# A change to a kernel

A Trainium2 kernel in raw Bass for eight cores. Each change is traced through the code before it is run; then its result is given, and at the end why.

## The inputs

From the reference program:

~~~python
D_MODEL = 2048
BATCH = 8
SEQ = 2048
DEPTH = 1
DEC_BATCH = 8
DEC_SEQ = 64
PAST_LEN = 1024
CHUNK = 64
Q_BLOCK = 128
FOX_HEADS = 12
FOX_HEAD_DIM = 128
FOX_WIDTH = FOX_HEADS * FOX_HEAD_DIM
CONV_WIDTH = 1536
CONV_K = 3
MEM_TOKENS = 256
MEM_HEADS = 4
MEM_HEAD_DIM = 256
MEM_WIDTH = MEM_HEADS * MEM_HEAD_DIM
N_BRANCH = 3
LN_EPS = 1e-5
NEG_INF = -1e30
DN_ALPHA = (2 * DEPTH) ** 0.25
DN_BETA = (8 * DEPTH) ** -0.25
IN_SIZES = (FOX_WIDTH, FOX_WIDTH, FOX_WIDTH, FOX_HEADS, FOX_WIDTH,
            CONV_WIDTH, CONV_WIDTH, CONV_WIDTH, CONV_WIDTH, MEM_WIDTH, MEM_WIDTH)
IN_WIDTH = 4 * FOX_WIDTH + FOX_HEADS + 4 * CONV_WIDTH + 2 * MEM_WIDTH
kernel_name = "fox_shortconv_memxattn_gated_hybrid_step"
def setup_inputs(seed: int = 0) -> dict:
    key = jax.random.key(seed)
    ks = jax.random.split(key, 24)
    f32 = jnp.float32
    L = DEPTH
    def nrm(k, shape, scale):
        return jax.random.normal(k, shape, f32) * scale
    return {
        "x_prompt": nrm(ks[0], (BATCH, SEQ, D_MODEL), 1.0),
        "x_sample": nrm(ks[1], (DEC_BATCH, DEC_SEQ, D_MODEL), 1.0),
        "mem_prompt": nrm(ks[2], (BATCH, MEM_TOKENS, D_MODEL), 1.0),
        "cache_fox_k": nrm(ks[3], (L, DEC_BATCH, PAST_LEN, FOX_HEADS, FOX_HEAD_DIM), 1.0),
        "cache_fox_v": nrm(ks[4], (L, DEC_BATCH, PAST_LEN, FOX_HEADS, FOX_HEAD_DIM), 1.0),
        "cache_fox_logf": jax.nn.log_sigmoid(nrm(ks[5], (L, DEC_BATCH, PAST_LEN, FOX_HEADS), 1.0) + 3.0),
        "state_conv": nrm(ks[6], (L, DEC_BATCH, CONV_K - 1, CONV_WIDTH), 1.0),
        "cache_mem_k": nrm(ks[7], (L, DEC_BATCH, MEM_TOKENS, MEM_HEADS, MEM_HEAD_DIM), 1.0),
        "cache_mem_v": nrm(ks[8], (L, DEC_BATCH, MEM_TOKENS, MEM_HEADS, MEM_HEAD_DIM), 1.0),
        "w_in": nrm(ks[9], (L, D_MODEL, IN_WIDTH), D_MODEL ** -0.5),
        "fox_bf": jnp.linspace(1.0, 4.0, FOX_HEADS)[None, :] + nrm(ks[10], (L, FOX_HEADS), 0.1),
        "conv_w": nrm(ks[11], (L, CONV_K, CONV_WIDTH), CONV_K ** -0.5),
        "conv_b": nrm(ks[12], (L, CONV_WIDTH), 0.01),
        "w_mem_kv": nrm(ks[13], (L, D_MODEL, 2 * MEM_WIDTH), D_MODEL ** -0.5),
        "w_fox_out": nrm(ks[14], (L, FOX_WIDTH, D_MODEL), FOX_WIDTH ** -0.5 * DN_BETA),
        "w_conv_out": nrm(ks[15], (L, CONV_WIDTH, D_MODEL), CONV_WIDTH ** -0.5 * DN_BETA),
        "w_mem_out": nrm(ks[16], (L, MEM_WIDTH, D_MODEL), MEM_WIDTH ** -0.5 * DN_BETA),
        "w_merge": nrm(ks[17], (L, D_MODEL, N_BRANCH * D_MODEL), D_MODEL ** -0.5),
        "b_merge": nrm(ks[18], (L, N_BRANCH * D_MODEL), 0.01),
        "w_o": nrm(ks[19], (L, D_MODEL, D_MODEL), D_MODEL ** -0.5 * DN_BETA),
        "ln_g": 1.0 + nrm(ks[20], (L, D_MODEL), 0.01),
        "ln_b": nrm(ks[21], (L, D_MODEL), 0.01),
    }
~~~

## The kernel

This version passes the check below. Parts that the changes do not touch are left out, as marked.

~~~python
import collections
import heapq
import numpy as np
import ml_dtypes
import concourse.bass as bass
import concourse.mybir as mybir
from concourse.bass_utils import run_bass_kernel_spmd
F32 = mybir.dt.float32
BF16 = mybir.dt.bfloat16
ALU = mybir.AluOpType
AF = mybir.ActivationFunctionType
PE, ACT, DVE, POOL, SP = "pe", "act", "dve", "pool", "sp"
ENGS = [PE, ACT, DVE, POOL, SP]
class Res:
    __slots__ = ("name", "w", "r")
    def __init__(self, name=""):
        self.name = name
        self.w = None
        self.r = {}
# ... lines 20 to 34 left out
class Sched:
# ... lines 36 to 57 left out
    def add(self, eng, fn, reads=(), writes=(), dmasem=None):
        op = Op(eng, fn)
        op.dmasem = dmasem
        for r in reads:
            self._dep(op, r.w)
        for w in writes:
            self._dep(op, w.w)
            for rr in w.r.values():
                self._dep(op, rr)
        if dmasem is not None:
            dmasem.count += 16
        key = dmasem if dmasem is not None else eng
        for r in reads:
            r.r[key] = op
        for w in writes:
            w.w = op
            w.r = {}
        self.ops[eng].append(op)
        return op
    def emit(self, block, es):
# ... lines 78 to 84 left out
        esem = {e: es.enter_context(nc.semaphore("prog_" + e)) for e in [PE, ACT, DVE, POOL]}
        for d in self.dmasems:
            d.sem = es.enter_context(nc.semaphore("dma_" + d.name))
# ... lines 88 to 100 left out
                        engobj.wait_ge(key, v)
                        waited[key] = v
                ins = op.fn(engobj)
                if op.dmasem is not None:
                    ins.then_inc(op.dmasem.sem, 16)
                elif op.marked:
                    ins.then_inc(esem[e], 1)
            if e == SP:
                for d in self.dmasems:
                    if d.count > 0:
                        engobj.wait_ge(d.sem, d.count)
        @block.tensor
        def _(eng):
            run(PE, eng)
        @block.scalar
        def _(eng):
            run(ACT, eng)
        @block.vector
        def _(eng):
            run(DVE, eng)
        @block.gpsimd
        def _(eng):
            run(POOL, eng)
        @block.sync
        def _(eng):
# ... lines 126 to 131 stand in the diff
    return lambda e: e.matmul(out, lhsT=in_, rhs=ident, start=True, stop=True)
def DMA(out, in_, **kw):
    return lambda e: e.dma_start(out=out, in_=in_, **kw)
def ACTF(out, in_, func, bias=None, scale=None):
    kw = {}
    if bias is not None:
        kw["bias"] = bias
    if scale is not None:
        kw["scale"] = scale
    return lambda e: e.activation(out=out, in_=in_, func=func, **kw)
def COPY(out, in_):
    def f(e):
        if hasattr(e, "activation"):
            return e.activation(out=out, in_=in_, func=AF.Copy)
        return e.tensor_copy(out=out, in_=in_)
    return f
def TT(out, in0, in1, op):
    return lambda e: e.tensor_tensor(out=out, in0=in0, in1=in1, op=op)
def TS(out, in0, s1, op0, s2=None, op1=None):
    if op1 is None:
        return lambda e: e.tensor_scalar(out=out, in0=in0, scalar1=s1, scalar2=None, op0=op0)
    return lambda e: e.tensor_scalar(out=out, in0=in0, scalar1=s1, scalar2=s2, op0=op0, op1=op1)
def STT(out, in0, scalar, in1, op0, op1):
    return lambda e: e.scalar_tensor_tensor(out=out, in0=in0, scalar=scalar, in1=in1, op0=op0, op1=op1)
D = 2048
NP = 2048
NS = 64
NT = NP + NS
# ... lines 160 to 168 left out
NB = 352
TB = [(NB * i, NB) for i in range(6)]
LB = 5
# ... lines 172 to 188 left out
IN_SPECS = [
    ("xp", [NP, D], F32), ("xs", [NS, D], F32),
    *[(f"xT{i}", [128, 16, NB], F32) for i in range(6)],
# ... lines 192 to 198 left out
    ("identb", [128, 128], BF16), ("identf", [128, 128], F32), ("onesb", [128, 128], BF16),
# ... lines 200 to 202 left out
class Sb:
# ... lines 204 to 207 left out
    def at(self, off, name, shape, dt, res):
# ... lines 209 to 214 left out
        for (o, e, rl) in self.live:
            if o < off + nb and off < e:
                for r0 in rl:
# ... lines 218 to 220 left out
                    for rr in r0.r.values():
                        inh[("r", k)] = rr
# ... lines 223 to 231 left out
    def tile(self, name, shape, dt, res):
        nb = int(np.prod(shape[1:])) * mybir.dt.size(dt)
        nb = (nb + 63) // 64 * 64
        assert self.top + nb <= self.hi, f"region overflow at {name}: {self.top + nb} > {self.hi}"
        t = self.sb.at(self.top, name, shape, dt, res)
        self.top += nb
        return t
# ... lines 239 to 251 left out
        self.S = S
# ... lines 253 to 256 left out
    def pe(self, fn, ncols, reads, writes):
        self.S.add(PE, fn, reads=reads, writes=writes)
        c = max(ncols, 96) / 2.4 + 3.0
        self.tick(c)
        return c
# ... lines 262 to 276 left out
class Filler:
    def __init__(self):
        self.q = collections.deque()
        self.credit = 0.0
    def add(self, *gens):
        self.q.extend(gens)
# ... lines 283 to 302 left out
def build():
    nc = bass.Bass("TRN2", target_bir_lowering=False)
    I = {n: nc.dram_tensor(n, s, dt, kind="ExternalInput").ap() for (n, s, dt) in IN_SPECS}
    O = {n: nc.dram_tensor(n, s, F32, kind="ExternalOutput").ap() for (n, s) in OUT_SPECS}
# ... lines 307 to 316 left out
    SB = Sb(nc)
    S = Sched(nc)
    E = Em(S)
    bank = nc.alloc_psum_tensor("bank", [128, 8, 512], F32)
    banks = [bank[:, i, :] for i in range(8)]
    bankr = [Res(f"bank{i}") for i in range(8)]
    BK = list(zip(banks, bankr))
    C0 = Region(SB, SB_LO, SB_LO + 6144)
    r_const = Res("const")
    r_c2 = Res("const2")
    identb = C0.tile("identb", [128, 128], BF16, [r_const])
    identf = C0.tile("identf", [128, 128], F32, [r_const])
    onesb = C0.tile("onesb", [128, 128], BF16, [r_const])
    masknegb = C0.tile("masknegb", [128, 128], BF16, [r_const])
    nbf = C0.tile("nbf", [H, 1], F32, [r_const])
    ones1 = C0.tile("ones1", [128, 1], F32, [r_const])
    epsb = C0.tile("epsb", [128, 1], F32, [r_const])
    bm = C0.tile("bm", [128, 48], F32, [r_c2])
    cwT = C0.tile("cwT", [128, 3, 12], F32, [r_c2])
    cbT = C0.tile("cbT", [128, 12], F32, [r_c2])
    sconvT = C0.tile("sconvT", [128, 12, 2], F32, [r_c2])
# ... lines 338 to 348 left out
    r_xT = [[Res(f"xT{b}_{i}") for i in range(4)] for b in range(6)]
    d_xT = [[S.dmasem(f"xT{b}_{i}") for i in range(4)] for b in range(6)]
    xall = SB.at(XT0, "xT", [128, 6, 16, NB], BF16, [r for rs in r_xT for r in rs])
    xT = [xall[:, b, :, :] for b in range(6)]
# ... lines 353 to 391 left out
    def load_next(si):
# ... lines 393 to 398 left out
        dst = t[:, 0:nk, :] if nk else t[:].rearrange("p a b -> p (a b)")
        S.add(POOL, DMA(dst, src), writes=[r], dmasem=d)
# ... lines 401 to 407 left out
    def proj(key, tb, drain, free=False, rq=None):
        t0, n = TB[tb]
        w, rw = W(key)
        bk, rb = PJ.next()
        for k in range(16):
            yield E.pe(MM(bk[:, 0:n], w[:, k, :], xT[tb][:, k, 0:n], k == 0, k == 15), n,
                       [rw, r_xT[tb][k // 4]] + ([rq[k // 4]] if rq else []), [rb])
# ... lines 415 to 454 left out
    def silu(bk, rb, n, dst, rd, exp):
        if not exp:
            S.add(ACT, ACTF(dst, bk[:, 0:n], AF.Silu), reads=[rb], writes=[rd])
# ... lines 458 to 460 left out
        S.add(ACT, ACTF(e[:, 0:n], bk[:, 0:n], AF.Exp, scale=-1.0), reads=[rb], writes=[re])
        S.add(ACT, COPY(g[:, 0:n], bk[:, 0:n]), reads=[rb], writes=[rg])
        def s1():
            S.add(DVE, TS(e[:, 0:n], e[:, 0:n], EMAX, ALU.min, 1.0, ALU.add), reads=[re], writes=[re])
            E.later(0.9, s2)
        def s2():
            S.add(ACT, ACTF(e[:, 0:n], e[:, 0:n], AF.Ln), reads=[re], writes=[re])
            S.add(ACT, ACTF(e[:, 0:n], e[:, 0:n], AF.Exp, scale=-1.0), reads=[re], writes=[re])
            E.later(1.3, s3)
        def s3():
            S.add(DVE, TT(dst, g[:, 0:n], e[:, 0:n], ALU.mult), reads=[rg, re], writes=[rd])
        E.later(0.9, s1)
    def g_k(h, tb, raw=False):
        i = h % 2
        def drain(bk, rb, t0, n):
            t, r = kv32.next()
            S.add(ACT, COPY(t[:, 0:n], bk[:, 0:n]), reads=[rb], writes=[r])
            def f():
                S.add(SP, DMA(O["kT_o"][h, :, t0:t0 + n], t[:, 0:n]), reads=[r], dmasem=d_kv[id(r)])
                S.add(POOL, COPY(kT[i][:, t0:t0 + n], t[:, 0:n]), reads=[r], writes=[r_k[i][tb]])
            E.later(0.7, f)
        return drain if raw else proj(("K", h), tb, drain, tb == LB)
    def g_v(h, tb, raw=False):
        def drain(bk, rb, t0, n):
            t, r = kv32.next()
            S.add(ACT, COPY(t[:, 0:n], bk[:, 0:n]), reads=[rb], writes=[r])
            def f():
                S.add(SP, DMA(O["vT_o"][h, :, t0:t0 + n], t[:, 0:n]), reads=[r], dmasem=d_kv[id(r)])
                S.add(POOL, COPY(vT[:, t0:t0 + n], t[:, 0:n]), reads=[r], writes=[r_vT[tb]])
            E.later(0.7, f)
        return drain if raw else proj(("V", h), tb, drain, tb == LB)
    def g_q(h, tb, raw=False):
        i = h % 2
        def drain(bk, rb, t0, n):
            S.add(ACT, COPY(qT[i][:, t0:t0 + n], bk[:, 0:n]), reads=[rb], writes=[r_q[i][tb]])
# ... lines 496 to 502 left out
    def vtrans(h, g):
        i = h % 2
        ch = range(g * 4, min(g * 4 + 4, 17))
        bk, rb = PJ.next()
        for j, c in enumerate(ch):
            t0, tn = TCH[c]
            yield E.pe(TRM(bk[0:tn, j * 128:(j + 1) * 128], vT[:, t0:t0 + tn], identb[:, :]), 128,
                       [r_vT[b] for b in blks(t0, tn)] + [r_const], [rb])
        if g < 4:
            S.add(ACT, COPY(vb[i][:, g * 4:g * 4 + 4, :], bk[:, :].rearrange("p (a b) -> p a b", b=128)),
                  reads=[rb], writes=[r_v[i][g]])
        else:
            S.add(ACT, COPY(vb[i][0:NS, 16, :], bk[0:NS, 0:128]), reads=[rb], writes=[r_v[i][g]])
# ... lines 516 to 535 left out
    def load_x(b):
        for q in range(4):
            S.add(POOL, DMA(xT[b][:, 4 * q:4 * q + 4, :], I[f"xT{b}"][:, 4 * q:4 * q + 4, :]),
                  writes=[r_xT[b][q]], dmasem=d_xT[b][q])
    r_k0 = [Res(f"k0_{q}") for q in range(4)]
    d_k0 = [S.dmasem(f"k0_{q}") for q in range(4)]
    for q in range(4):
        S.add(POOL, DMA(xT[0][:, 4 * q:4 * q + 4, :], I["xT0"][:, 4 * q:4 * q + 4, :]), writes=[r_xT[0][q]], dmasem=d_xT[0][q])
# ... lines 544 to 556 left out
    for t, n in ((identb, "identb"), (identf, "identf"), (onesb, "onesb"), (masknegb, "masknegb"), (nbf, "fox_bf")):
        S.add(SP, DMA(t[:], I[n]), writes=[r_const], dmasem=dconst)
    S.add(SP, DMA(lcT[:, 0:PAST], I["clfT"]), writes=[r_lc], dmasem=d_lc)
    for t, n in ((bm, "b_merge"), (cwT, "conv_w"), (cbT, "conv_b"), (sconvT, "sconv")):
        S.add(SP, DMA(t[:], I[n]), writes=[r_c2], dmasem=dc2)
    S.add(DVE, lambda e: e.memset(ones1[:], 1.0), writes=[r_const])
    S.add(DVE, lambda e: e.memset(epsb[:], LN_EPS), writes=[r_const])
    S.add(DVE, TS(nbf[:], nbf[:], -1.0, ALU.mult), reads=[r_const], writes=[r_const])
    def SCAN(out, data1, n, init):
        return lambda e: e.tensor_tensor_scan(out=out, data0=ones1[0:H, 0:1].broadcast_to([H, n]), data1=data1,
                                               initial=init, op0=ALU.mult, op1=ALU.add)
    S.add(DVE, SCAN(cumS[:, 0:PAST], lcT[:, 0:PAST], PAST, 0.0), reads=[r_lc, r_const], writes=[r_cus])
# ... lines 569 to 571 left out
    def pro_block(tb, gens):
        t0, n = TB[tb]
        bs = [PPJ.next() for _ in gens]
        for q in range(4):
            for (key, drain), (bk, rb) in zip(gens, bs):
                for k in range(4 * q, 4 * q + 4):
                    if key is None:
                        E.pe(MM(bk[0:H, 0:n], wf[:, k, :], xT[tb][:, k, 0:n], k == 0, k == 15), n, [r_wf, r_xT[tb][q]], [rb])
                    else:
                        w, rw = W(key)
                        E.pe(MM(bk[:, 0:n], w[:, k, :], xT[tb][:, k, 0:n], k == 0, k == 15), n, [rw, r_xT[tb][q]], [rb])
# ... lines 583 to 588 left out
    def drain_f(tb, bk, rb, t0, n):
        t, r = et.next()
        S.add(ACT, ACTF(t[0:H, 0:n], bk[0:H, 0:n], AF.Exp, bias=nbf[:, 0:1], scale=-1.0), reads=[rb, r_const], writes=[r])
        S.add(ACT, ACTF(t[0:H, 0:n], t[0:H, 0:n], AF.Ln, bias=1.0), reads=[r], writes=[r])
# ... lines 593 to 595 left out
        S.add(DVE, SCAN(cumP[:, t0:t0 + np_], logfT[:, t0:t0 + np_], np_, init), reads=[r_lf[tb], r_const, r_cum], writes=[r_cum])
        S.add(SP, DMA(O["lf_o"][:, t0:t0 + n], logfT[:, t0:t0 + n]), reads=[r_lf[tb]], dmasem=d_lf)
        S.add(SP, DMA(cum_scr[:, t0:t0 + np_], cumP[:, t0:t0 + np_]), reads=[r_cum], writes=[r_cscr[tb]], dmasem=d_cs[tb])
        if tb == LB:
            S.add(DVE, SCAN(cumS[:, PAST:PAST + NS], logfT[:, NP:NT], NS, cumS[:, PAST - 1:PAST]),
                  reads=[r_lf[LB], r_const, r_cus], writes=[r_cus])
            S.add(SP, DMA(cum_scr[:, NP:NP + NS], cumS[:, PAST:PAST + NS]), reads=[r_cus], writes=[r_cscr[6]], dmasem=d_cs[6])
    def ncc_group(part):
        bk, rb = PJ.next()
        if part == 0:
            for c in range(8):
                E.pe(TR(bk[:, c * H:(c + 1) * H], cumP[:, c * 128:(c + 1) * 128], identf[0:H, 0:H]), 96, [r_cum, r_const], [rb])
# ... lines 608 to 610 left out
        for c in range(8, 16):
            E.pe(TR(bk[:, c * H:(c + 1) * H], cumP[:, c * 128:(c + 1) * 128], identf[0:H, 0:H]), 96, [r_cum, r_const], [rb])
        for c in range(9):
            n = 128 if c < 8 else NS
            E.pe(TR(bk[0:n, (16 + c) * H:(17 + c) * H], cumS[:, c * 128:c * 128 + n], identf[0:H, 0:H]), 96, [r_cus, r_const], [rb])
# ... lines 616 to 621 left out
    def load_cqb(h, qb):
# ... lines 623 to 633 left out
        def fmask():
            m, rm = cqd.next()
            e[2], e[3] = m, rm
            if qb == 4:
                S.add(POOL, TT(m[0:NS, 0:NS], t[0:NS, :], masknegb[0:NS, 0:NS], ALU.add), reads=[r, r_const], writes=[rm])
            else:
                S.add(POOL, TT(m[:, :].rearrange("p (c q) -> p c q", q=128), t[:, :].rearrange("p (c q) -> p c q", q=128),
                               masknegb[:, :].unsqueeze(1).broadcast_to([128, 4, 128]), ALU.add),
                      reads=[r, r_const], writes=[rm])
# ... lines 643 to 646 left out
    mq_ = collections.deque()
# ... lines 648 to 656 left out
    def qb_end(h, qb, ob, ro, ac, rac, t_on):
        t0, n = QB[qb]
        (hi, rhi), (lo, rlo) = hl.next(), hl.next()
        def f1():
            S.add(POOL, COPY(hi[:, 0:n], ac[:, 0:n]), reads=[rac], writes=[rhi])
            S.add(POOL, TT(lo[:, 0:n], ac[:, 0:n], hi[:, 0:n], ALU.subtract), reads=[rac, rhi], writes=[rlo])
            E.later(2.8, f2)
        def f2():
            bk, rb = PJ.next()
            E.pe(MM(bk[:, 0:n], onesb[:, :], hi[:, 0:n], True, False), n, [rhi, r_const], [rb])
            E.pe(MM(bk[:, 0:n], onesb[:, :], lo[:, 0:n], False, True), n, [rlo, r_const], [rb])
            l, rrl = rl.next()
            S.add(ACT, ACTF(l[:, 0:n], bk[:, 0:n], AF.Ln), reads=[rb], writes=[rrl])
            S.add(ACT, ACTF(l[:, 0:n], l[:, 0:n], AF.Exp, scale=-1.0), reads=[rrl], writes=[rrl])
            E.later(1.6, lambda: f3(l, rrl))
        def f3(l, rrl):
            o, r = on.next()
            S.add(DVE, TT(o[:, 0:n], ob[:, 0:n], l[:, 0:n], ALU.mult), reads=[ro, rrl], writes=[r])
            E.later(0.7, lambda: f4(o, r))
        def f4(o, r):
            a, ra = aob.next()
            for b in blks(t0, n):
                c0, cn = TB[b]
                lo_, hi_ = max(c0, t0), min(c0 + cn, t0 + n)
                S.add(POOL, TT(a[:, lo_ - t0:hi_ - t0], o[:, lo_ - t0:hi_ - t0], sg[b][:, lo_ - c0:hi_ - c0], ALU.mult),
                      reads=[r, r_sg[b]], writes=[ra])
            def f5():
                for p in range(t0 // 704, (t0 + n - 1) // 704 + 1):
                    lo_, hi_ = max(704 * p, t0), min(704 * p + 704, t0 + n)
                    S.add(SP, DMA(a_scr[0][p][:, h, lo_ - 704 * p:hi_ - 704 * p], a[:, lo_ - t0:hi_ - t0]), reads=[ra],
                          writes=[r_as[0][p]], dmasem=d_ao[id(ra)])
# ... lines 688 to 710 left out
    def step(s):
# ... lines 712 to 721 left out
        ob, ro = q.o
# ... lines 723 to 727 left out
        if kc == "A":
            kcT, rk, _, vc, rv, _ = cache[i]
            y, ry = rl.next()
            def pre():
                S.add(DVE, TT(y[:, :].rearrange("p (c q) -> p c q", q=NS),
                              cq[:, 0:NS].unsqueeze(1).broadcast_to([128, 8, NS]),
                              ncc[:, 16:24, h].unsqueeze(2).broadcast_to([128, 8, NS]), ALU.add),
                      reads=[rcq, r_ncc2], writes=[ry])
            pre()
            for c in range(8):
                E.pe(MM(sb[:, c * NS:(c + 1) * NS], kcT[:, c * 128:(c + 1) * 128], qT[i][:, t0:t0 + NS], True, True), NS,
                     [rk] + rq, [rs])
            S.add(DVE, STT(x[:, :], sb[:, :], SCALE, y[:, :], ALU.mult, ALU.add), reads=[rs, ry], writes=[rx])
            E.later(T_EXP, lambda: S.add(ACT, ACTF(p[:, :], x[:, :], AF.Exp), reads=[rx], writes=[rp]))
# ... lines 742 to 744 left out
            def pv():
                for c in range(8):
                    E.pe(MM(ob[:, 0:NS], vc[:, c, :], p[:, c * NS:(c + 1) * NS], c == 0, False), NS, [rv, rp], [ro])
            E.later(T_PV, pv)
            return
        if kc == "B":
            kn, kl, vv, rk, rv, bias, diag = NS, kT[i][:, NP:NT], vb[i][0:NS, 16, :], r_k[i][LB], r_v[i][4], ncc[0:NS, 24, h:h + 1], True
        else:
            kn, kl, vv = 128, kT[i][:, kc * 128:(kc + 1) * 128], vb[i][:, kc, :]
            rk, rv = None, r_v[i][kc // 4]
            bias, diag = ncc[:, kc, h:h + 1], kc >= 4 * qb
        rks = [rk] if rk is not None else [r_k[i][b] for b in blks(kc * 128, 128)]
        E.pe(MM(sb[0:kn, n0:n], kl, qT[i][:, t0 + n0:t0 + n], True, True), nn, rks + rq, [rs])
# ... lines 758 to 763 left out
        E.later(T_EXP, lambda: S.add(ACT, ACTF(p[0:kn, n0:n], x[0:kn, n0:n], AF.Exp, bias=bias),
                                   reads=[rx, r_ncc if kc != "B" and kc < 8 else r_ncc2], writes=[rp]))
        def facc():
# ... lines 767 to 769 left out
            if q.p0 is not None:
                p0, rp0 = q.p0
                q.p0 = None
                if n0 > 0:
                    S.add(DVE, COPY(ac[:, 0:n0], p0[:, 0:n0]), reads=[rp0], writes=[rac])
                S.add(DVE, TT(ac[:, n0:n], p0[:, n0:n], p[:, n0:n], ALU.add), reads=[rp0, rp], writes=[rac])
                return
            S.add(DVE, TT(ac[0:kn, n0:n], ac[0:kn, n0:n], p[0:kn, n0:n], ALU.add), reads=[rac, rp], writes=[rac])
        E.later(T_ACC, facc)
        def pv():
            E.pe(MM(ob[:, n0:n], vv, p[0:kn, n0:n], first, last), nn, [rv, rp], [ro])
        E.later(T_PV, pv)
        if last:
            qb_end(h, qb, ob, ro, ac, rac, T_ACC + 0.8)
# ... lines 784 to 786 left out
    def conv_groups(c, exp):
# ... lines 788 to 790 left out
        S.add(POOL, COPY(u[:, NP + 2:NP + 4], sconvT[:, c, :]), reads=[r_c2], writes=[ru[7]])
        st_ = {}
        for tb in range(6):
            t0, n = TB[tb]
            nr = n if tb < LB else n + 2
            def dC(bk, rb, t0, n):
                t, r = cgr.next()
                st_["cg"] = (t, r)
                S.add(ACT, COPY(t[:, 0:n], bk[:, 0:n]), reads=[rb], writes=[r])
            def dH(bk, rb, t0, n, tb=tb, nr=nr):
                t, r = st_["cg"]
                if tb < LB:
                    S.add(DVE, TT(u[:, 2 + t0:2 + t0 + n], bk[:, 0:n], t[:, 0:n], ALU.mult), reads=[rb, r], writes=[ru[tb]])
                else:
                    S.add(DVE, TT(u[:, 2 + t0:2 + NP], bk[:, 0:PPART], t[:, 0:PPART], ALU.mult), reads=[rb, r], writes=[ru[tb]])
                    S.add(DVE, TT(u[:, 4 + NP:4 + NP + NS], bk[:, PPART:n], t[:, PPART:n], ALU.mult), reads=[rb, r], writes=[ru[tb]])
                y, ry = ctr.next()
                st_["t"] = (y, ry)
                rr = [ru[tb], ru[tb - 1] if tb else ru[6]] + ([ru[7]] if tb == LB else [])
                S.add(DVE, TS(y[:, 0:nr], u[:, t0 + 2:t0 + 2 + nr], cwT[:, 2, c:c + 1], ALU.mult, cbT[:, c:c + 1], ALU.add),
                      reads=rr + [r_c2], writes=[ry])
                for k in (1, 0):
                    S.add(DVE, STT(y[:, 0:nr], u[:, t0 + k:t0 + k + nr], cwT[:, k, c:c + 1], y[:, 0:nr], ALU.mult, ALU.add),
                          reads=rr + [r_c2, ry], writes=[ry])
                if tb == LB:
                    S.add(POOL, COPY(utail[:, c, :], u[:, NP:NP + 2]), reads=[ru[LB]], writes=[r_ut])
                    S.add(POOL, COPY(ustail[:, c, :], u[:, NP + NS + 2:NP + NS + 4]), reads=[ru[LB]], writes=[r_ut])
# ... lines 818 to 821 left out
            def dB(bk, rb, t0, n, tb=tb):
# ... lines 823 to 825 left out
                if tb < LB:
                    S.add(DVE, TT(z[:, 0:n], bk[:, 0:n], y[:, 0:n], ALU.mult), reads=[rb, ry], writes=[rz])
                else:
                    S.add(DVE, TT(z[:, 0:PPART], bk[:, 0:PPART], y[:, 0:PPART], ALU.mult), reads=[rb, ry], writes=[rz])
                    S.add(DVE, TT(z[:, PPART:n], bk[:, PPART:n], y[:, PPART + 2:n + 2], ALU.mult), reads=[rb, ry], writes=[rz])
                def f():
                    a, ra = aob.next()
                    S.add(POOL, TT(a[:, 0:n], z[:, 0:n], g[:, 0:n], ALU.mult), reads=[rz, rg], writes=[ra])
                    E.later(1.2, lambda: S.add(SP, DMA(a_scr[1][tb // 2][:, c, NB * (tb % 2):NB * (tb % 2) + n], a[:, 0:n]), reads=[ra],
                                               writes=[r_as[1][tb // 2]], dmasem=d_ao[id(ra)]))
# ... lines 836 to 907 left out
    XSB = SB_HI - 3 * 3 * 8 * NB * 2
# ... lines 909 to 920 left out
    def memkv(i):
        w, rw = W(("MKV", i))
        bk, rb = PJ.next()
        for k in range(16):
            E.pe(MM(bk[:, 0:MT], w[:, k, :], memT[0][:, k, :], k == 0, k == 15), MT, [rw, r_memT], [rb])
        Wfree(("MKV", i), 1.0)
        t, r = m32.next()
        S.add(ACT, COPY(t[:], bk[:, 0:MT]), reads=[rb], writes=[r])
        def f():
            dst = O["mkT_o"][i] if i < 8 else O["mvT_o"][i - 8]
            S.add(SP, DMA(dst, t[:]), reads=[r], dmasem=d_m32[id(r)])
            if i < 8:
                S.add(DVE, COPY(mkT[0][:, i, :], t[:]), reads=[r], writes=[r_mk[0][i]])
            else:
                S.add(DVE, COPY(mvT[:, i - 8, :], t[:]), reads=[r], writes=[r_mvT[i - 8]])
        E.later(0.4, f)
    def mvtrans(g):
        bk, rb = PJ.next()
        for m in range(2):
            for j in range(2):
                E.pe(TRM(bk[:, (2 * m + j) * 128:(2 * m + j + 1) * 128], mvT[:, 2 * g + j, m * 128:(m + 1) * 128], identb[:, :]),
                     128, [r_mvT[2 * g + j], r_const], [rb])
        S.add(ACT, COPY(mv[0][:, :, 2 * g:2 * g + 2, :], bk[:, :].rearrange("p (a b c) -> p a b c", a=2, b=2)),
              reads=[rb], writes=[r_mv[0][g]])
    for i in list(range(8, 16)) + list(range(8)):
        memkv(i)
        if i < 8 and i % 2 == 1:
            mvtrans(i // 2)
    E.settle()
    mq = []
    for i in range(2):
        rs = [Res(f"mq{i}_{d}") for d in range(2)]
        mq.append((MA.tile("mq", [128, 2, NB], BF16, rs), rs))
    sgm = []
    for i in range(2):
        rs = [Res(f"sgm{i}_{d}") for d in range(2)]
        sgm.append((MA.tile("sgm", [128, 2, NB], F32, rs), rs))
    mpt = MA.ring("mpt", 4, [128, NB], BF16)
    mrl = MA.ring("mrl", 1, [128, NB], F32)
    MB = Region(SB, W0, W0 + 17024)
    mon = MB.ring("mon", 2, [128, NB], F32)
    gx = MB.ring("gx", 2, [128, NB], F32)
    ge = MB.ring("ge", 2, [128, NB], F32)
    aom = MB.ring("aom", 3, [128, NB], BF16)
    d_aom = {id(r): S.dmasem(f"aom{i}") for i, (t, r) in enumerate(aom.items)}
    r_xs = [[Res(f"xs{p}_{i}") for i in range(3)] for p in range(3)]
    xs = [SB.at(XSB + 16896 * p, f"xs{p}", [128, 3, 8, NB], BF16, r_xs[p]) for p in range(3)]
    def xsum(p, i):
        t1, t2, q1, q2 = xT[2 * p], xT[2 * p + 1], r_xT[2 * p], r_xT[2 * p + 1]
# ... lines 970 to 980 stand in the diff
        for d in range(2):
            def dq(bk, rb, t0, n, d=d):
                S.add(ACT, COPY(mq[i][0][:, d, 0:n], bk[:, 0:n]), reads=[rb], writes=[mq[i][1][d]])
            yield from proj(("MQ", h, d), tb, dq, tb == LB)
        for d in range(2):
            def dg(bk, rb, t0, n, d=d):
                silu(bk, rb, n, sgm[i][0][:, d, 0:n], sgm[i][1][d], True)
            yield from proj(("MG", h, d), tb, dg, tb == LB)
    d_as2 = {}
    units = [(h, tb) for h in range(4) for tb in range(6)]
    runall(mproj(0, 0, 0))
    for ui, (h, tb) in enumerate(units):
        i = ui % 2
        t0, n = TB[tb]
        parts = [(0, n, 0)] if tb < LB else [(0, PPART, 0), (PPART, n, 1)]
        pts = []
        for mc in range(2):
            sb, rs = BK[3 + mc]
            for (a, b, s) in parts:
                for dc in range(2):
                    E.pe(MM(sb[:, a:b], mkT[s][:, h * 2 + dc, mc * 128:(mc + 1) * 128], mq[i][0][:, dc, a:b], dc == 0, dc == 1),
                         b - a, [r_mk[s][h * 2 + dc], mq[i][1][dc]], [rs])
            p, rp = mpt.next()
            pts.append((p, rp))
            S.add(ACT, ACTF(p[:, 0:n], sb[:, 0:n], AF.Exp, scale=MSCALE), reads=[rs], writes=[rp])
        if ui + 1 < len(units):
# ... lines 1007 to 1017 stand in the diff
        for dc in range(2):
            ob, ro = BK[5 + dc]
            for (a, b, s) in parts:
                for mc in range(2):
                    E.pe(MM(ob[:, a:b], mv[s][:, mc, h * 2 + dc, :], pts[mc][0][:, a:b], mc == 0, mc == 1),
                         b - a, [r_mv[s][h if s == 0 else mc], pts[mc][1]], [ro])
        l, rrl = mrl.next()
        S.add(ACT, ACTF(l[:, 0:n], bl[:, 0:n], AF.Ln), reads=[rbl], writes=[rrl])
        S.add(ACT, ACTF(l[:, 0:n], l[:, 0:n], AF.Exp, scale=-1.0), reads=[rrl], writes=[rrl])
        def fin(h=h, tb=tb, i=i, n=n, l=l, rrl=rrl):
            for dc in range(2):
                ob, ro = BK[5 + dc]
                o, r = mon.next()
                S.add(DVE, TT(o[:, 0:n], ob[:, 0:n], l[:, 0:n], ALU.mult), reads=[ro, rrl], writes=[r])
                a, ra = aom.next()
                S.add(POOL, TT(a[:, 0:n], o[:, 0:n], sgm[i][0][:, dc, 0:n], ALU.mult), reads=[r, sgm[i][1][dc]], writes=[ra])
                S.add(SP, DMA(a_scr[2][tb // 2][:, h * 2 + dc, NB * (tb % 2):NB * (tb % 2) + n], a[:, 0:n]), reads=[ra],
                      writes=[r_as[2][tb // 2]], dmasem=d_aom[id(ra)])
        E.later(1.2, fin)
    WSO = (W0 + 33408, W0 + 45184)
    ws, r_ws = [], []
    for i in range(2):
        rs = [Res(f"ws{i}_{m}") for m in range(3)]
        r_ws.append(rs)
        ws.append(None)
    def ws_tile(i):
        if ws[i] is None:
            ws[i] = SB.at(WSO[i], f"ws{i}", [128, 3, 8, 128], BF16, r_ws[i])
        return ws[i]
    pairs = []
    for c in range(1, 12):
        pairs.append((("CC", c), ("CH", c)))
        pairs.append((("CG", c), ("CB", c)))
    NCV = len(pairs)
    for u in range(3):
        for j in range(8):
            pairs.append((("WM", u, 2 * j), ("WM", u, 2 * j + 1)))
    NPR = len(pairs)
    order = [(w, p) for w in range(NPR - 2) for p in range(3)] + [(w, p) for p in range(3) for w in (NPR - 2, NPR - 1)]
    def wsum(w, i):
        (a, ra), (b, rb) = W(pairs[w][0]), W(pairs[w][1])
# ... lines 1059 to 1079 stand in the diff
    r_a7 = [Res("a7_0"), Res("a7_1")]
    a7.append((TA.tile("a7_0", [128, 2 * NB], BF16, [r_a7[0]]), r_a7[0]))
    o4b = SB.at(W0 + 39552, "o4b", [128, 4, NB], F32, [r_o4[1]])
    ws_tile(1)
    a7.append((SB.at(W0 + 51328, "a7_1", [128, 2 * NB], BF16, [r_a7[1]]), r_a7[1]))
    a7 = Ring(a7)
    d_a7 = {id(r): S.dmasem(f"a7_{i}") for i, r in enumerate(r_a7)}
    TU = Region(SB, W0, W0 + 17280)
    ur = TU.ring("u", 2, [128, 708], F32)
    yr = TU.ring("y", 4, [128, 708], F32)
    O4C = Ring([(o4a, r_o4[0]), (o4b, r_o4[1])])
    O4G = None
    d_o4 = [S.dmasem(f"o4_{i}") for i in range(3)]
    side = collections.deque()
    def pump(us):
        while side and us > 0:
            tag, cost, fn = side.popleft()
            fn()
            us -= cost
    def flush(tag):
        while side and side[0][0] <= tag:
            side.popleft()[2]()
    flat = lambda t: t[:].rearrange("p a b -> p (a b)")
    ylive = {}
    ulast = [None]
    def cons_a(n, c, p, o, ro):
        f = flat(o)
        def mul():
# ... lines 1108 to 1110 left out
            else:
                pu, rpu = ulast[0]
                S.add(ACT, COPY(u[:, 0:2], pu[:, 704:706]), reads=[rpu], writes=[ru])
            ulast[0] = (u, ru)
            if p < 2:
                S.add(DVE, TT(u[:, 2:706], f[:, 0:704], f[:, 704:1408], ALU.mult), reads=[ro], writes=[ru])
            else:
                S.add(POOL, COPY(u[:, 642:644], sconvT[:, c, :]), reads=[r_c2], writes=[ru])
                S.add(DVE, TT(u[:, 2:642], f[:, 0:640], f[:, 704:1344], ALU.mult), reads=[ro], writes=[ru])
                S.add(DVE, TT(u[:, 644:708], f[:, 640:704], f[:, 1344:1408], ALU.mult), reads=[ro], writes=[ru])
        nr = 704 if p < 2 else 706
        def tap0():
# ... lines 1123 to 1125 left out
            S.add(DVE, TS(y[:, 0:nr], u[:, 2:2 + nr], cwT[:, 2, c:c + 1], ALU.mult, cbT[:, c:c + 1], ALU.add),
                  reads=[ru, r_c2], writes=[ry])
        def tap(k):
            y, ry = ylive[(c, p)]
            u, ru = ulast[0]
            S.add(DVE, STT(y[:, 0:nr], u[:, k:k + nr], cwT[:, k, c:c + 1], y[:, 0:nr], ALU.mult, ALU.add),
                  reads=[ru, r_c2, ry], writes=[ry])
            if k == 0 and p == 2:
                S.add(POOL, COPY(utail[:, c, :], u[:, 640:642]), reads=[ru], writes=[r_ut])
                S.add(POOL, COPY(ustail[:, c, :], u[:, 706:708]), reads=[ru], writes=[r_ut])
        side.append((n, 0.9, mul))
        side.append((n, 0.55, tap0))
        side.append((n, 0.95, lambda: tap(1)))
        side.append((n, 0.95, lambda: tap(0)))
    def cons_b(n, c, p, o, ro):
        f = flat(o)
        S.add(ACT, ACTF(f[:, 0:704], f[:, 0:704], AF.Silu), reads=[ro], writes=[ro])
        def z():
            y, ry = ylive.pop((c, p))
            if p < 2:
                S.add(DVE, TT(f[:, 704:1408], f[:, 704:1408], y[:, 0:704], ALU.mult), reads=[ro, ry], writes=[ro])
            else:
                S.add(DVE, TT(f[:, 704:1344], f[:, 704:1344], y[:, 0:640], ALU.mult), reads=[ro, ry], writes=[ro])
                S.add(DVE, TT(f[:, 1344:1408], f[:, 1344:1408], y[:, 642:706], ALU.mult), reads=[ro, ry], writes=[ro])
            a, ra = a7.next()
            S.add(POOL, TT(a[:], f[:, 704:1408], f[:, 0:704], ALU.mult), reads=[ro], writes=[ra])
# ... lines 1152 to 1189 stand in the diff
            g = w - NCV
            cons_g(n, g // 8, g % 8, p, o, ro, d_o4[r_o4.index(ro)])
        if last_of[w] == n:
            for key in pairs[w]:
                Wfree(key, 0.2)
    def push_sums(n, k):
        for _ in range(k):
            if not sums_todo:
                return
            w, i = sums_todo[0]
            if w >= 2 and n <= last_of[w - 2]:
                return
            sums_todo.popleft()
            side.append((n, 0.65, lambda w=w, i=i: wsum(w, i)))
    for n, (w, p) in enumerate(order):
        i = n % 2
        if first_of[w] == n:
            while sums_todo and sums_todo[0][0] <= w:
                w_, i_ = sums_todo.popleft()
# ... lines 1209 to 1222 stand in the diff
        else:
            if O4G is None:
                flush(n - 1)
                o4c = SB.at(W0 + 11392, "o4c", [128, 4, NB], F32, [r_o4[2]])
                O4G = Ring([(o4c, r_o4[2]), O4C.next(), O4C.next()])
# ... lines 1228 to 1241 stand in the diff
            S.add(SP, DMA(O["cvp_o"], utail[:]), reads=[r_ut], dmasem=d_ut)
            S.add(SP, DMA(O["cvs_o"], ustail[:]), reads=[r_ut], dmasem=d_ut)
        if n == 3 * NCV + 2:
            load_a(2, 0)
        if n == len(order) - 5:
            load_a(0, 0)
            load_a(1, 0)
        if n == len(order) - 3:
            load_a(0, 1)
            load_a(1, 1)
    flush(len(order))
    OU = [(j, p) for p in range(3) for j in (0, 1)] + [(j, p) for j in range(2, 14) for p in range(3)] \
        + [(j, p) for p in range(3) for j in (14, 15)]
    gb_ = []
    for i, off in enumerate([11392, 14208, 17024, 19840, 22656, 25472, 28288]):
        r = Res(f"g{i}")
        gb_.append((SB.at(W0 + off, f"g{i}", [128, 2, NB], F32, [r]), r))
    gr = Ring(gb_)
    d_g = {id(r): S.dmasem(f"g{i}") for i, (t, r) in enumerate(gr.items)}
    TR_ = Region(SB, W0 + 42368, W0 + 53632)
    tr = TR_.ring("tr", 3, [128, 2, NB], F32)
    mbr = TR_.ring("mb", 2, [128, 2 * NB], BF16)
    d_mb = {id(r): S.dmasem(f"mb{i}") for i, (t, r) in enumerate(mbr.items)}
    PAIR = Ring([0, 2, 4, 6])
    gl = {}
# ... lines 1267 to 1304 left out
    def load_x32(tc):
# ... lines 1306 to 1313 left out
        src = I["xp"][t0:t0 + tn, :] if tc < 16 else I["xs"]
        S.add(SP, DMA(t[0:tn, :], src), writes=[r], dmasem=d_x32[id(r)])
    for n, (j, p) in enumerate(OU):
        acc_ = None
        for u in range(3):
            b0 = PAIR.next()
            wo, rwo = W(("WO", u, j))
            at, ra = a_t[(u, p)]
            for hf in range(2):
                for k in range(NCH[u]):
                    E.pe(MM(bank[:, b0 + hf, 0:NB], wo[:, k, :], at[:, k, NB * hf:NB * hf + NB], k == 0, k == NCH[u] - 1), NB,
                         [rwo, ra], [bankr[b0 + hf]])
# ... lines 1326 to 1330 left out
            S.add(DVE, TT(t[:], bank[:, b0:b0 + 2, 0:NB], g[:], ALU.mult), reads=[bankr[b0], bankr[b0 + 1], rg], writes=[r])
            if u == 0:
                acc_ = (t, r)
            elif u == 1:
                S.add(DVE, TT(acc_[0][:], acc_[0][:], t[:], ALU.add), reads=[acc_[1], r], writes=[acc_[1]])
            else:
                mb, rmb = mbr.next()
                S.add(DVE, TT(mb[:], flat(acc_[0]), flat(t), ALU.add), reads=[acc_[1], r], writes=[rmb])
        def out(j=j, p=p, mb=mb, rmb=rmb):
            t0 = 704 * p
            for i in range(t0 // 256, (t0 + 703) // 256 + 1):
                a, b = max(t0, 256 * i), min(t0 + 704, 256 * i + 256)
                S.add(SP, DMA(mb_scr[i][:, j, a - 256 * i:b - 256 * i], mb[:, a - t0:b - t0]), reads=[rmb],
                      writes=[r_mb[j][p]], dmasem=d_mb[id(rmb)])
# ... lines 1345 to 1381 left out
    for tc, (t0, tn) in enumerate(TCH):
# ... lines 1383 to 1388 left out
        def kmm(db, k):
            w, rw = wo_piece(k)
            bk, rb = hb[db]
            E.pe(MM(bk[0:tn, :], mt_[:, k, o0:o0 + tn], w[:, db * 512:(db + 1) * 512], k == 0, k == 15), 512,
# ... lines 1393 to 1411 left out
        S.add(DVE, lambda e, o_=m[0:tn, 0:2], i_=stats[s][0:tn, :, :].rearrange("p a b -> p (a b)"): e.bn_aggr(out=o_, in_=i_),
              reads=[r_stat[s]], writes=[r_stat[s]])
        S.add(ACT, ACTF(m[0:tn, 2:3], m[0:tn, 1:2], AF.Sqrt, bias=epsb[0:tn, 0:1]), reads=[r_stat[s], r_const], writes=[r_stat[s]])
        S.add(DVE, lambda e, o_=m[0:tn, 2:3]: e.reciprocal(out=o_, in_=o_), reads=[r_stat[s]], writes=[r_stat[s]])
        S.add(DVE, STT(m[0:tn, 3:4], m[0:tn, 0:1], -1.0, m[0:tn, 2:3], ALU.mult, ALU.mult), reads=[r_stat[s]], writes=[r_stat[s]])
        dst = O["y_p"][t0:t0 + tn, :] if tc < 16 else O["y_s"]
        if tc < 16:
            S.add(ACT, ACTF(x[0:tn, :], x[0:tn, :], AF.Identity, bias=m[0:tn, 3:4], scale=m[0:tn, 2:3]),
                  reads=[r, r_stat[s]], writes=[r])
            S.add(DVE, TT(x[0:tn, :], x[0:tn, :], lng[0:tn, :], ALU.mult), reads=[r, r_ln[0]], writes=[r])
            S.add(POOL, TT(x[0:tn, :], x[0:tn, :], lnb[0:tn, :], ALU.add), reads=[r, r_ln[1]], writes=[r])
            S.add(SP, DMA(dst, x[0:tn, :]), reads=[r], dmasem=d_yo[id(r)])
        else:
# ... lines 1425 to 1429 left out
            S.add(ACT, ACTF(x[0:tn, c], x[0:tn, c], AF.Identity, bias=m[0:tn, 3:4], scale=m[0:tn, 2:3]),
                  reads=[rp[3], r_stat[s]], writes=[rp[3]])
            S.add(POOL, TT(x[0:tn, c], x[0:tn, c], lng[0:tn, c], ALU.mult), reads=[rp[3], r_ln[0]], writes=[rp[3]])
            S.add(POOL, TT(x[0:tn, c], x[0:tn, c], lnb[0:tn, c], ALU.add), reads=[rp[3], r_ln[1]], writes=[rp[3]])
            for i in range(3):
                c = slice(i * 512, (i + 1) * 512)
                S.add(DVE, STT(x[0:tn, c], x[0:tn, c], m[0:tn, 0:1], lng[0:tn, c], ALU.subtract, ALU.mult),
# ... lines 1437 to 1439 left out
                S.add(SP, DMA(dst[:, c], x[0:tn, c]), reads=[rp[i]], dmasem=d_yo[id(r)])
            S.add(SP, DMA(dst[:, 1536:2048], x[0:tn, 1536:2048]), reads=[rp[3]], dmasem=d_yo[id(r)])
    import contextlib
    es = contextlib.ExitStack()
    with nc.Block() as block:
        S.emit(block, es)
    return nc
def make_in_maps(inputs):
# ... lines 1448 to 1450 left out
    onesb = np.ones((128, 128), dtype=np.float32).astype(ml_dtypes.bfloat16)
# ... lines 1452 to 1461 left out
    shared = {
# ... lines 1463 to 1475 left out
        "identb": identb, "identf": identf, "onesb": onesb, "masknegb": masknegb,
    }
    maps = []
    for b in range(8):
        m = dict(shared)
        m["xp"] = f(inputs["x_prompt"][b])
        m["xs"] = f(inputs["x_sample"][b])
        xa = np.concatenate([m["xp"], m["xs"]], axis=0)
        for i, (t0, n) in enumerate(TB):
            m[f"xT{i}"] = f(xa[t0:t0 + n].T.reshape(16, 128, n).transpose(1, 0, 2))
# ... lines 1486 to 1518 left out
~~~

## The check

Each version is built for the chip and then run in the instruction-level simulator with its race detector on. The run must end, and the outputs must be finite and agree with the reference within bounds. A version can fail by a data race, a semaphore race, a deadlock, NaN or inf, wrong values, a read of memory that it has not written, or a refusal by the build. The simulator fills memory that was never written with NaN and refuses most reads of bytes that still belong to an earlier tile.

## Change 1, to the kernel above

~~~diff
--- before.py
+++ after.py
@@ -126,6 +126,8 @@
             run(SP, eng)
 def MM(out, lhsT, rhs, start, stop):
     return lambda e: e.matmul(out, lhsT=lhsT, rhs=rhs, start=start, stop=stop)
+def MMG(out, lhsT, rhs, start, stop):
+    return lambda e: e.matmul(out, lhsT=lhsT, rhs=rhs, start=start, stop=stop, skip_group_check=True)
 def TR(out, in_, ident):
     return lambda e: e.transpose(out=out, in_=in_, identity=ident)
 def TRM(out, in_, ident):
@@ -970,11 +972,10 @@
         b11, b12, b21, b22 = t1[:, 0:8, :], t2[:, 0:8, :], t1[:, 8:16, :], t2[:, 8:16, :]
         r11, r12, r21, r22 = q1[0:2], q2[0:2], q1[2:4], q2[2:4]
         o, x, y, op, rd, wr = (
-            (xs[p][:, 0, :, :], b11, b22, ALU.add, r11 + r22, [r_xs[p][0]]),
-            (xs[p][:, 1, :, :], b11, b12, ALU.add, r11 + r12, [r_xs[p][1]]),
-            (xs[p][:, 2, :, :], b21, b22, ALU.add, r21 + r22, [r_xs[p][2]]),
-            (b12, b12, b22, ALU.subtract, r12 + r22, r12),
-            (b21, b21, b11, ALU.subtract, r21 + r11, r21),
+            (xs[p][:, 0, :, :], b22, b12, ALU.subtract, r22 + r12, [r_xs[p][0]]),
+            (b12, b12, b11, ALU.subtract, r12 + r11, r12),
+            (xs[p][:, 1, :, :], b22, b12, ALU.subtract, r22 + r12, [r_xs[p][1]]),
+            (xs[p][:, 2, :, :], b21, xs[p][:, 1, :, :], ALU.subtract, r21 + [r_xs[p][1]], [r_xs[p][2]]),
         )[i]
         S.add(DVE, TT(o, x, y, op), reads=rd, writes=wr)
     def mproj(h, tb, i):
@@ -1007,11 +1008,11 @@
             runall(mproj(units[ui + 1][0], units[ui + 1][1], 1 - i))
         else:
             E.settle()
-        if 4 <= ui < 13:
-            xsum((ui - 4) // 3, (ui - 4) % 3)
+        if 4 <= ui < 7:
+            xsum(ui - 4, 0)
         if ui in (18, 20, 22):
-            xsum((ui - 18) // 2, 3)
-            xsum((ui - 18) // 2, 4)
+            for m in (1, 2, 3):
+                xsum((ui - 18) // 2, m)
         bl, rbl = BK[7]
         for mc in range(2):
             E.pe(MM(bl[:, 0:n], onesb[:, :], pts[mc][0][:, 0:n], mc == 0, mc == 1), n, [pts[mc][1], r_const], [rbl])
@@ -1059,21 +1060,20 @@
         t, rt = ws_tile(w % 2), r_ws[w % 2]
         a11, a12, a21, a22 = a[:, 0:8, :], a[:, 8:16, :], b[:, 0:8, :], b[:, 8:16, :]
         o, x, y, op, rd, wr = (
-            (t[:, 2, :, :], a11, a12, ALU.add, [ra], [rt[2]]),
-            (t[:, 1, :, :], a21, a22, ALU.add, [rb], [rt[1]]),
-            (t[:, 0, :, :], a11, a22, ALU.add, [ra, rb], [rt[0]]),
-            (a12, a12, a22, ALU.subtract, [ra, rb], [ra]),
-            (a21, a21, a11, ALU.subtract, [ra, rb], [rb]),
+            (t[:, 0, :, :], a21, a22, ALU.add, [rb], [rt[0]]),
+            (a21, a11, a21, ALU.subtract, [ra, rb], [rb]),
+            (t[:, 1, :, :], a22, a21, ALU.subtract, [rb], [rt[1]]),
+            (t[:, 2, :, :], a12, t[:, 1, :, :], ALU.subtract, [ra, rt[1]], [rt[2]]),
         )[i]
         S.add(DVE, TT(o, x, y, op), reads=rd, writes=wr)
-    for i in range(5):
+    for i in range(4):
         wsum(0, i)
     E.settle()
-    r_t = [Res("t52_0"), Res("t52_1")]
-    r_s = Res("s2")
+    for i in (2, 5):
+        E.pe(MM(bank[:, i, 0:NB], onesb[:, :], xT[0][:, 0, :], True, True), NB, [r_const, r_xT[0][0]], [bankr[i]])
+    r_t = [Res("es0"), Res("es1")]
     TA = Region(SB, W0 + 17280, W0 + 33408)
-    t52 = [TA.tile(f"t52_{i}", [128, 2, NB], F32, [r_t[i]]) for i in range(2)]
-    s2 = TA.tile("s2", [128, 2, NB], F32, [r_s])
+    es_ = [TA.tile(f"es{i}", [128, NB], F32, [r_t[i]]) for i in range(2)]
     r_o4 = [Res(f"o4_{i}") for i in range(3)]
     o4a = TA.tile("o4a", [128, 4, NB], F32, [r_o4[0]])
     a7 = []
@@ -1152,38 +1152,38 @@
             E.later(2.5, lambda: S.add(SP, DMA(a_scr[1][p][:, c, :], a[:]), reads=[ra], writes=[r_as[1][p]], dmasem=d_a7[id(ra)]))
         side.append((n, 0.9, z))
     def cons_g(n, u, j, p, o, ro, d):
-        f = flat(o)
         def sg():
             for i in range(2):
                 col = u * 16 + 2 * j + i
-                S.add(ACT, ACTF(f[:, 704 * i:704 * i + 704], f[:, 704 * i:704 * i + 704], AF.Sigmoid, bias=bm[:, col:col + 1]),
+                S.add(ACT, ACTF(o[:, 2 * i + 1, :], o[:, 2 * i + 1, :], AF.Sigmoid, bias=bm[:, col:col + 1]),
                       reads=[ro, r_c2], writes=[ro])
             S.add(SP, DMA(g_scr[u][j][p], o[:]), reads=[ro], writes=[r_gs[u][j][p]], dmasem=d)
         side.append((n, 0.0, sg))
-    def s_mm(lhs, rl_, rhs, rr, bi):
+    def s_mm(lhs, rl_, rhs, rr, bi, fresh):
         for k in range(8):
-            E.pe(MM(bank[:, bi, 0:NB], lhs[:, k, :], rhs[:, k, :], k == 0, k == 7), NB, rl_ + rr, [bankr[bi]])
+            E.pe(MMG(bank[:, bi, 0:NB], lhs[:, k, :], rhs[:, k, :], fresh and k == 0, k == 7), NB, rl_ + rr, [bankr[bi]])
+    def s_copy(dst, rd, bi):
+        S.add(ACT, COPY(dst, bank[:, bi, 0:NB]), reads=[bankr[bi]], writes=[rd])
     def s_prods(w, p):
         (a, ra), (b, rb) = W(pairs[w][0]), W(pairs[w][1])
         t, rt = ws[w % 2], r_ws[w % 2]
         t1, t2, q1, q2 = xT[2 * p], xT[2 * p + 1], r_xT[2 * p], r_xT[2 * p + 1]
         return {
-            1: (t[:, 0, :, :], [rt[0]], xs[p][:, 0, :, :], [r_xs[p][0]]),
-            2: (t[:, 1, :, :], [rt[1]], t1[:, 0:8, :], q1[0:2]),
-            3: (a[:, 0:8, :], [ra], t2[:, 0:8, :], q2[0:2]),
-            4: (b[:, 8:16, :], [rb], t1[:, 8:16, :], q1[2:4]),
-            5: (t[:, 2, :, :], [rt[2]], t2[:, 8:16, :], q2[2:4]),
-            6: (b[:, 0:8, :], [rb], xs[p][:, 1, :, :], [r_xs[p][1]]),
-            7: (a[:, 8:16, :], [ra], xs[p][:, 2, :, :], [r_xs[p][2]]),
+            1: (a[:, 0:8, :], [ra], t1[:, 0:8, :], q1[0:2]),
+            2: (a[:, 8:16, :], [ra], t1[:, 8:16, :], q1[2:4]),
+            3: (t[:, 2, :, :], [rt[2]], t2[:, 8:16, :], q2[2:4]),
+            4: (b[:, 8:16, :], [rb], xs[p][:, 2, :, :], [r_xs[p][2]]),
+            5: (t[:, 0, :, :], [rt[0]], t2[:, 0:8, :], q2[0:2]),
+            6: (t[:, 1, :, :], [rt[1]], xs[p][:, 1, :, :], [r_xs[p][1]]),
+            7: (b[:, 0:8, :], [rb], xs[p][:, 0, :, :], [r_xs[p][0]]),
         }
     last_of = {w: max(n for n, (w_, p_) in enumerate(order) if w_ == w) for w in range(NPR)}
     first_of = {w: min(n for n, (w_, p_) in enumerate(order) if w_ == w) for w in range(NPR)}
     o4_of = {}
-    sums_todo = collections.deque((w, i) for w in range(1, NPR) for i in range(5))
+    sums_todo = collections.deque((w, i) for w in range(1, NPR) for i in range(4))
     def final(n):
         w, p = order[n]
         o, ro = o4_of.pop(n)
-        S.add(DVE, TT(o[:, 0:4:3, :], bank[:, 4:6, 0:NB], s2[:], ALU.add), reads=[bankr[4], bankr[5], r_s], writes=[ro])
         if w < NCV:
             (cons_a if w % 2 == 0 else cons_b)(n, 1 + w // 2, p, o, ro)
         else:
@@ -1209,14 +1209,25 @@
                 side.append((n, 0.65, lambda w=w_, i=i_: wsum(w, i)))
             flush(n)
         m = s_prods(w, p)
-        s_mm(*m[5], 0)
-        pump(1.1)
-        s_mm(*m[2], 1)
-        S.add(ACT, COPY(t52[i][:], bank[:, 0:2, 0:NB]), reads=[bankr[0], bankr[1]], writes=[r_t[i]])
+        ba, be, bb = (0, 1, 2) if n % 2 == 0 else (3, 4, 5)
+        es1, r_e = es_[i], r_t[i]
+        def out(c, bi):
+            if w < NCV:
+                s_copy(o[:, 2 * c, :], ro, bi)
+            else:
+                col = 2 * (w - NCV) + c
+                S.add(ACT, ACTF(o[:, 2 * c, :], bank[:, bi, 0:NB], AF.Sigmoid, bias=bm[:, col:col + 1]),
+                      reads=[bankr[bi], r_c2], writes=[ro])
+        s_mm(*m[1], ba, True)
+        s_copy(bank[:, bb, 0:NB], bankr[bb], ba)
         pump(1.2)
-        s_mm(*m[4], 2)
+        s_mm(*m[5], be, True)
+        s_copy(es1[:], r_e, be)
         pump(1.2)
-        s_mm(*m[3], 3)
+        s_mm(*m[6], bb, False)
+        s_copy(bank[:, be, 0:NB], bankr[be], bb)
+        pump(1.2)
+        s_mm(*m[2], ba, False)
         if w < NCV:
             flush(n - 2)
             o, ro = O4C.next()
@@ -1228,14 +1239,17 @@
             flush(n - 3)
             o, ro = O4G.next()
         o4_of[n] = (o, ro)
-        S.add(DVE, TT(s2[:], bank[:, 2:4, 0:NB], t52[i][:], ALU.subtract), reads=[bankr[2], bankr[3], r_t[i]], writes=[r_s])
-        S.add(DVE, TT(o[:, 1:3, :], bank[:, 3:1:-1, 0:NB], t52[i][:], ALU.add), reads=[bankr[2], bankr[3], r_t[i]], writes=[ro])
-        s_mm(*m[1], 6)
-        S.add(DVE, TT(s2[:], bank[:, 6:7, 0:NB].broadcast_to([128, 2, NB]), s2[:], ALU.add), reads=[bankr[6], r_s], writes=[r_s])
-        s_mm(*m[7], 4)
+        out(0, ba)
+        pump(1.2)
+        s_mm(*m[7], bb, False)
+        s_copy(bank[:, ba, 0:NB], bankr[ba], bb)
         push_sums(n, 2)
+        s_mm(*m[3], be, False)
+        S.add(DVE, TT(o[:, 1:4:2, :], bank[:, be:bb + 1, 0:NB], es1[:].unsqueeze(1).broadcast_to([128, 2, NB]), ALU.add),
+              reads=[bankr[be], bankr[bb], r_e], writes=[ro])
         pump(1.0)
-        s_mm(*m[6], 5)
+        s_mm(*m[4], ba, False)
+        out(1, ba)
         final(n)
         if n == 3 * NCV + 1:
             d_ut = S.dmasem("utail")
~~~

### Trace

1. Hunks in order.
- `MMG`: a matmul with `skip_group_check=True`.
- `xsum`: four DVE operations; writes `xs[p][:,0..2]` and, in place, `b12` = `xT[2p+1][:,0:8]`.
- Calls: `xsum(ui-4,0)` at ui 4..6; entries 1, 2, 3 at ui 18, 20, 22.
- `wsum`: four operations on `ws` slots 0..2, in place on `a21`. Two added matmuls write banks 2 and 5. `es0`, `es1` replace `t52`, `s2`.
- `cons_g`: sigmoid on rows 1, 3 of `o`. `s_mm` gains `fresh`, `s_copy` is new, the product table changes.
- `final` loses its DVE add; `sums_todo` uses `range(4)`.
- Loop, first half: banks (0,1,2) or (3,4,5), ScalarE copies between PSUM banks, new `out`.
- Loop, second half: products 2, 7, 3, 4 accumulate; one DVE add into `o[:, 1:4:2, :]`.

2. Is the algebra right? The matmul forms lhsT.T @ rhs, with C rows from `a`, `b` and columns from `t1`, `t2`.
Weights: t0 = S1 = A21+A22. `a21` becomes S3 = A11−A21. t1 = A22−S3 = A22+A21−A11 = S2. t2 = A12−S2 = S4.
Activations: xs0 = T3 = B22−B12, taken before `b12` changes. `b12` becomes T1 = B12−B11. xs1 = B22−T1 = T2. xs2 = B21−T2.
Products: P1 = A11·B11, P2 = A12·B21, P3 = S4·B22, P4' = A22(B21−T2), P5 = S1·T1, P6 = S2·T2, P7 = S3·T3.
Bank flow on n=0: bank 0 = P1, copied to bank 2. Bank 1 = P5, copied to `es0`. Bank 2 = P1+P6 = U2, copied to bank 1. Bank 0 = P1+P2 = C11, sent to row 0. Bank 2 = U2+P7 = U3, copied to bank 0. Bank 1 = U2+P3.
The DVE add gives row 1 = U2+P3+P5 and row 3 = U3+P5. Bank 0 = U3+P4' goes to row 2.
Scalar test: A = (1,2;3,4), B = (5,6;7,8). S1=7, S3=−2, S2=6, S4=−4, T1=1, T2=7, T3=2, xs2=0. P1=5, P2=14, P5=7, P6=42, P7=−4, P3=−32, P4'=0. Rows: 19, 47−32+7=22, 43, 43+7=50. These equal A·B. Row order C11, C12, C21, C22 is what `flat(o)` expects: `a` outputs in 0:704, `b` outputs in 704:1408.

3. Do the accumulations onto ScalarE-written data add or overwrite? The Trainium skill, "PSUM — Partial Sum Buffer", states that ScalarE writes leave the written-bits alone, that a matmul without start adds only where the bit is set, and that a start clears the whole bank's bits on the quadrants it writes.
Banks `ba` and `be` get a start matmul over 128 partitions × columns 0:352 in the same trip, so their bits are set before the later copies.
Bank `bb` never gets a start inside the loop. `MM(bank[:, i, 0:NB], onesb[:, :], xT[0][:, 0, :], True, True)` sets bits on banks 2 and 5 over columns 0:352. This matters for bank 5: the last unit (tb=5) runs parts (0,PPART) and (PPART,n), and the second start clears the first part's bits. The added matmul restores them.
No printed loop line starts a matmul on banks 2 or 5, so the bits survive through n=1, a middle trip and n=137 (46 pairs × 3 − 1, odd, banks 3, 4, 5).

4. Is the added matmul itself ordered and finite? It follows `E.settle()`; `fin` reads bank 5 under `ro`, and the write to `bankr[5]` depends on those readers through `w.r.values()`. `xT[0][:, 0, :]` is b11 of p=0, which the new `xsum` never writes. The result is replaced by `s_copy` before any use; `s_copy` writes `bankr[bb]` and so depends on that matmul.

5. Bank conflicts. Each `s_copy` lists its source as read and its PSUM destination as write. On n=0 the copy 0→2 runs while PE fills bank 1, a different bank. `s_mm(*m[6], bb)` waits on that copy. Copy 2→1 waits on product 6 and follows the copy 1→`es0` as a write after read on `bankr[1]`. Product 2 into bank 0 waits on the reader copy. Copy 2→0 follows `out(0, ba)`.
Can ACT and DVE read bank 2 together? The ACT copy 2→0 reads `bankr[2]`, and the DVE add reads `bankr[1]`, `bankr[2]`; `add` makes no edge between two reads. The same page counts read against read as a collision. The DVE add lists `writes=[ro]`, whose last writer is `out(0, ba)` on ACT, issued before the copy 2→0, so that edge does not cover the copy.

6. Is there another chain from that copy to the DVE add? The add depends on `bankr[1].w` = last matmul of product 3. Product 3 writes bank 1 and depends on the copy 2→1, the `ws` slot 2 and `xT`; none of these follows the copy 2→0. `bankr[2].w` is the last matmul of product 7, which precedes the copy. `es0` was written earlier. `push_sums` only queues work, and no `pump` stands between. The PE wait on the copy 2→0 comes with product 4, after the DVE add's producer. So the ACT read of `bank[:, bb, 0:NB]` and the DVE read of `bank[:, be:bb+1, 0:NB]` have no semaphore order, on all 128 partitions, on every trip from n=0. The body of `_dep` is left out, but `add` passes it only writers for reads. The gap is about eight matmuls of 352 columns, which is timing and not ordering.

7. `xsum` timing. At ui 4..6 only `xs` is written. At ui=18 (h=3, tb=0) `mproj` of unit 19 (tb=1) has been issued, so altering `xT[1][:,0:8]` comes after its last projection read, tracked by `r12`. Likewise ui=20 for `xT[3]`, and ui=22 for `xT[5]` after unit 23's projection.

8. `wsum` hazards. The in-place write of `a21` is on `rb` after t0 read it; t1 reads the new value; t2 reads `rt[1]`. `push_sums` holds pair w until n > `last_of[w-2]`. All are tracked.

9. Operands and space. ScalarE may write fp32 to PSUM. The DVE add has one PSUM input. `TA` shrinks: 2×1408 bytes replace 3×2816. `col = 2*(w-NCV)+c` equals u·16+2j+c and reaches 47 of 48. Rows 0, 2 get the sigmoid in `out`, rows 1, 3 in `sg`: each once. `es_[i]` is rewritten at n+2 after the DVE read under `r_e`. Chained bf16 sums add some rounding over the earlier scheme; the bound is not printed.

10. Weighing. Algebra, written-bits, space and write-side ordering close. The open fault is the unordered pair of reads of bank `bb` by ScalarE and VectorE, first on bank 2 at n=0, present by construction on every trip. Extra rounding is only possible and would be met later. If the detector ignores read against read, the version would run through. The forecast is a PSUM bank conflict reported as a data race.

Verdict before the run: it fails with a data race (chance of passing: 42 in 100).

### Result

The version failed with a data race.

~~~text
PsumBankConflict: PSUM bank conflict (core 0): DVE READ(bank) and the earlier Activation READ(bank) both use PSUM bank 2, partitions 0-31, and nothing orders them: the earlier instruction is Activation instruction #1591 and engine DVE is only synchronized with Activation instructions through #1590.
Prior Instruction I-26897 : ACT Activation out=[dt.float32@bank_set:[[4096, 128], [1, 352]]] in=[dt.float32@bank_set+1024:[[4096, 128], [1, 352]], 0, 1, 0] func=ActivationFunctionType.Copy  update:S[prog_act]++1
Current Instruction I-33156 : DVE TensorTensor out=[dt.float32@o4a_120_162_set+352:[[1408, 128], [704, 2], [1, 352]]] in=[dt.float32@bank_set+512:[[4096, 128], [512, 2], [1, 352]], dt.float32@es0_118_160_set:[[352, 128], [0, 2], [1, 352]]] op=AluOpType.add  update:S[prog_dve]++1
~~~

## Trying a fix

Steps 5 and 6 found this: at n=0 Activation #1591 is `s_copy(bank[:, ba, 0:NB], bankr[ba], bb)` reading bank 2, and the DVE add knows Activation only through #1590. The add must wait for that reader; listing `bankr[bb]` among its writes supplies the edge for both bank triples.

~~~diff
--- before.py
+++ after.py
@@ -1247,5 +1247,5 @@
         s_mm(*m[3], be, False)
         S.add(DVE, TT(o[:, 1:4:2, :], bank[:, be:bb + 1, 0:NB], es1[:].unsqueeze(1).broadcast_to([128, 2, NB]), ALU.add),
-              reads=[bankr[be], bankr[bb], r_e], writes=[ro])
+              reads=[bankr[be], bankr[bb], r_e], writes=[ro, bankr[bb]])
         pump(1.0)
         s_mm(*m[4], ba, False)
~~~

`add` now walks `bankr[bb].r` and makes the DVE add wait for the ScalarE copy. The next copy into `bb`, two trips later, waits for the add through `bankr[bb].w`. Product 4 gains no edge and no cycle forms, since the copy needs only product 7. What remains is what the race hid: the sums onto ScalarE-written banks, which the traced written-bits support, and the added bf16 rounding against an unprinted bound. Passing is the likelier outcome. Chance of passing: 80 in 100.

The patched version passed the check.

The run confirms the missing edge, and that the sums onto ScalarE-written banks and the bf16 rounding stay within the check in the simulator; the patched version was not run on a chip. The patch cures the fault and gives up only the overlap of the two reads of `bb`. The forecast's "the copy needs only product 7" is false: through `bankr[ba]` it also follows product 2 and `out(0, ba)`. Still no cycle forms.

## Why change 1 failed

The deciding rule comes from the Trainium skill, "PSUM — Partial Sum Buffer": two engines must not access one bank × quadrant at once, even read against read.

Before the change no bank in a trip had readers on both engines: ScalarE copied banks 0 and 1 into `t52`, and VectorE read banks 2 to 6.

On a chip (not run), only eight matmuls separate the two reads. If they overlap, that page gives status 1004 and mostly wrong read data.

The trace in hindsight. Steps 5 and 6 decided it, and both hold. Step 6 rested partly on the left-out body of `_dep`; the message's "through #1590" confirms that the edge is missing. The doubt in step 10 is settled: the detector does report read against read. The rounding doubt in step 9 was a guess, since the bound is not printed. The patched version keeps the same arithmetic and written-bit handling and passed, so both hold in the simulator. The trace named no second fault, and no run showed one.

To carry over. When a change makes ScalarE and VectorE read the same quadrant of a PSUM bank under a hand-written scheduler that orders reads only after writers, check that something orders the two reads, by a direct edge or by a chain of edges.
